# A change to a kernel

A Trainium2 kernel in Tile. Each change is traced through the code before it is run; then its result is given, and at the end why.

## The inputs

From the reference program:

~~~python
D_MODEL = 1024
BATCH = 1
SEQ = 2048
DEPTH = 1
GRID_W = 64
CTX_LEN = 256
D_MIX = D_MODEL
F_WIDTH = D_MIX // 4
N_FGROUPS = 4
FGROUP_DIM = F_WIDTH // N_FGROUPS
SSD_WIDTH = D_MIX - F_WIDTH
SSD_HEAD_DIM = 64
SSD_HEADS = SSD_WIDTH // SSD_HEAD_DIM
SSD_GROUPS = 4
HEADS_PER_GROUP = SSD_HEADS // SSD_GROUPS
D_STATE = 128
BC_WIDTH = SSD_GROUPS * D_STATE
CONV_DIM = SSD_WIDTH + 2 * BC_WIDTH
D_CONV = 7
CHUNK = 128
XBC_OFF = F_WIDTH + SSD_WIDTH
IN_WIDTH = XBC_OFF + CONV_DIM + 2 * SSD_HEADS
D_FF = -(-8 * D_MODEL // (3 * 256)) * 256
N_MOD = 6
EPS = 1e-6
kernel_name = 'fourier_ssd_hybrid_prefix_block'
_drawn_inputs = setup_inputs
def setup_inputs(seed: int = 0) -> dict:
    key = jax.random.key(seed)
    ks = jax.random.split(key, 24)
    nrm = lambda k, shape, fan_in: jax.random.normal(k, shape, jnp.float32) * fan_in ** -0.5
    gain = lambda k, n: 1.0 + 0.05 * jax.random.normal(k, (DEPTH, n), jnp.float32)
    dt0 = jnp.exp(jax.random.uniform(ks[10], (DEPTH, 2, SSD_HEADS), jnp.float32)
                  * (math.log(0.1) - math.log(0.001)) + math.log(0.001))
    return {
        'x': jax.random.normal(ks[0], (BATCH, SEQ, D_MODEL), jnp.float32),
        'c': jax.random.normal(ks[1], (BATCH, D_MODEL), jnp.float32),
        'ctx': jax.random.normal(ks[2], (BATCH, CTX_LEN, D_MODEL), jnp.float32),
        'c_ctx': jax.random.normal(ks[3], (D_MODEL,), jnp.float32),
        'w_ada': nrm(ks[4], (DEPTH, D_MODEL, N_MOD * D_MODEL), D_MODEL),
        'b_ada': 0.01 * jax.random.normal(ks[5], (DEPTH, N_MOD * D_MODEL), jnp.float32),
        'g_pre_mix': gain(ks[6], D_MODEL),
        'g_post_mix': gain(ks[7], D_MODEL),
        'g_pre_ffn': gain(ks[8], D_MODEL),
        'g_post_ffn': gain(ks[9], D_MODEL),
        'w_in': nrm(ks[11], (DEPTH, D_MODEL, IN_WIDTH), D_MODEL),
        'conv_w': nrm(ks[12], (DEPTH, CONV_DIM, D_CONV), D_CONV),
        'conv_b': 0.01 * jax.random.normal(ks[13], (DEPTH, CONV_DIM), jnp.float32),
        'dt_bias': dt0 + jnp.log(-jnp.expm1(-dt0)),
        'a_log': jnp.log(jax.random.uniform(ks[14], (DEPTH, 2, SSD_HEADS), jnp.float32, 1.0, 16.0)),
        'd_skip': 1.0 + 0.1 * jax.random.normal(ks[15], (DEPTH, SSD_HEADS), jnp.float32),
        'g_ssd': gain(ks[16], SSD_WIDTH),
        'w_out': nrm(ks[17], (DEPTH, D_MIX, D_MODEL), D_MIX),
        'w_gate': nrm(ks[18], (DEPTH, D_MODEL, D_FF), D_MODEL),
        'w_up': nrm(ks[19], (DEPTH, D_MODEL, D_FF), D_MODEL),
        'w_down': nrm(ks[20], (DEPTH, D_FF, D_MODEL), D_FF),
    }
def setup_inputs(seed=0):
    import zlib
    import numpy as np
    out = dict(_drawn_inputs(seed))
    spreads = {}
    factors = {'ctx': 5.439, 'c_ctx': 3.494, 'b_ada': 3.351, 'conv_b': 8.0, 'd_skip': 27.769}
    for name, (base, spread) in spreads.items():
        noise = np.random.default_rng([zlib.crc32(name.encode()), seed]).standard_normal(out[name].shape)
        drawn = base * np.exp(spread * noise) if base else spread * noise
        out[name] = __import__('jax').numpy.asarray(drawn.astype(out[name].dtype))
    for name, factor in factors.items():
        out[name] = (out[name] * factor).astype(out[name].dtype)
    return out
~~~

## The kernel

This version passes the check below. Parts that the changes do not touch are left out, as marked.

~~~python
import heapq
import math
from contextlib import ExitStack
from types import SimpleNamespace
import numpy as np
import concourse.bass as bass
import concourse.tile as tile
from concourse import mybir
from concourse._compat import with_exitstack
F32 = mybir.dt.float32
F32R = mybir.dt.float32r
BF16 = mybir.dt.bfloat16
# ... lines 13 to 15 left out
PSUM = bass.MemoryType.PSUM
DRAM = bass.MemoryType.DRAM
P = 128
D = 1024
# ... lines 20 to 26 left out
XB, BB, CB, ZB = 6, 4, 4, 6
# ... lines 28 to 61 left out
class Pace:
# ... lines 63 to 74 left out
    def start(self, gen, delay=0.0):
        chain = SimpleNamespace(gen=gen, done=False, t=self.now + delay)
        self.push(chain)
        return chain
# ... lines 79 to 81 left out
    def step(self, chain):
        self.t = chain.t
        wait = next(chain.gen, self)
        chain.done = wait is self
        chain.t = self.t + (0.0 if chain.done else wait or 0.0)
        self.t = self.now
    def due(self):
        while self.heap and self.heap[0][0] <= self.now:
            chain = heapq.heappop(self.heap)[2]
            if not chain.done:
                self.step(chain)
                if not chain.done:
                    self.push(chain)
    def drain(self, *chains, until=lambda: False):
        self.forced += 1
        for chain in chains:
            while not chain.done and not until():
                issued = self.issued
                self.step(chain)
                if self.issued == issued and not chain.done and self.heap:
                    other = heapq.heappop(self.heap)[2]
                    if not other.done:
                        if other is not chain:
                            self.step(other)
                        if not other.done:
                            self.push(other)
        self.forced -= 1
class Paced:
    def __init__(self, engine, name, pace):
        self.engine, self.name, self.pace, self.table = engine, name, pace, None
    def __getattr__(self, op):
        issue = getattr(self.engine, op)
        def call(out, *args, **kw):
# ... lines 115 to 120 left out
            elif self.name == "ACT":
# ... lines 122 to 125 left out
            elif self.name == "DVE":
# ... lines 127 to 133 left out
def fourier_ssd_block(ctx, tc, a):
    nc = tc.nc
    pace = Pace()
    V, S, G, T = (Paced(e, n, pace) for e, n in
# ... lines 138 to 155 left out
    wp = ctx.enter_context(tc.tile_pool(name="wp", bufs=2))
# ... lines 157 to 160 left out
    px = pxs.enter_context(tc.tile_pool(name="px", bufs=2, space=PSUM))
# ... lines 162 to 164 left out
        return px.tile([P, 2, 512], F32, tag="y", name="y", bufs=1)
    def bank():
        return px.tile([P, 512], F32, tag="a", name="a")
    def act(slot, dt=F32R, shape=(P, KD, 512)):
# ... lines 169 to 172 left out
        raw = wp.tile(shape, F32, tag="raw", name="raw", bufs=4)
        dma(raw, src)
        return raw
    def wparts(raw, shape, engine=V, first=None, pool=wp, tags=("hi", "lo")):
# ... lines 177 to 179 left out
        engine.tensor_tensor(lo, raw, hi.bitcast(F32), op=ALU.subtract)
# ... lines 181 to 183 left out
    def rsqrt_steps(ssq, n, scale, out):
# ... lines 185 to 188 left out
        G.tensor_tensor(y, ms, mhalf[:, 0:n], op=ALU.pow)
        out.append(y)
        yield
    def rsqrt_cols(ssq, n, scale):
        out = []
        for _ in rsqrt_steps(ssq, n, scale, out):
            pass
        return out[0]
    def steps(gen, n=99):
        for _ in range(n):
            if next(gen, 0) == 0:
                return
# ... lines 201 to 211 left out
    def load_rows(pool, src, tags=("xt",) * 4):
        xt = []
        for t, rows in enumerate(src):
            xx = pool.tile([P, D], F32, tag=tags[t], name="xt", bufs=4 if tags[t] == "xt" else 2)
            dma(xx, rows)
            xt.append(xx)
        return xt
    def norm_steps(pool, xt, junk="v"):
# ... lines 220 to 226 left out
        for _ in rsqrt_steps(ssq[:, 0:n], n, 1.0 / D, rs):
# ... lines 228 to 231 left out
    def modulate_steps(pool, xt, hi, lo, scol, shcol, psum, tags=("v",), share=False, ks=range(KD)):
        n = len(xt)
        w = n * P
        for k in ks:
# ... lines 236 to 241 left out
            (G if share and k % 4 in (1, 2) else V).tensor_tensor(lo[:, k, 0:w], v[:, 0:w], hi[:, k, 0:w].bitcast(F32),
                                                        op=ALU.subtract)
            yield
    def section_rows(sec, i=0):
# ... lines 246 to 271 left out
    wa = [[act(t, F32, (P, 4, 2, 512)) for _ in range(2)] for t in "BC"]
    def ada_load(half, kb):
        src = w_ada[kb * P : (kb + 1) * P, 0 : 2 * D].rearrange("p (q h c) -> h p q c", q=2, h=2)
        dma(wa[half][kb // 4][:, kb % 4], src[half])
# ... lines 276 to 279 left out
    def ada_block(half, kb):
        if kb == 0:
            pa[half] = pair()[:, 0, 0:256]
        for n in range(4):
            w = wa[half][kb // 4][:, kb % 4, n // 2, n % 2 * 256 : (n % 2 + 1) * 256]
            T.matmul(pa[half][32 * n : 32 * n + 32], c32[:, kb, :], w, start=kb == 0, stop=kb == KD - 1)
    def mod_columns(half, mrow):
# ... lines 287 to 290 left out
        ks = slice(4 * half, 4 * half + 4)
# ... lines 292 to 298 left out
    def ada_steps():
        for i in range(4):
            acc = g_.tile([P, D], F32, tag="adacc", name="adacc", bufs=1)
            for kb in range(KD):
                wa = wp.tile([P, D], F32, tag="raw", name="adaw", bufs=4)
# ... lines 304 to 310 left out
                else:
                    S.activation(wa, wa, AF.Copy, scale=ccol[:, kb : kb + 1])
                    G.tensor_tensor(acc, acc, wa, op=ALU.add)
                yield 2.0
            br = wp.tile([1, D], F32, tag="raw", name="br", bufs=4)
# ... lines 316 to 323 left out
                gr = wp.tile([1, D], F32, tag="raw", name="gr", bufs=4)
# ... lines 325 to 338 left out
    xtok_d = [scratch(f"xtok{h}", [8 if h < 2 else 2, P, XB * P]) for h in range(3)]
    btok_d = [scratch(f"btok{h}", [8 if h < 2 else 2, P, BB * P]) for h in range(3)]
    bT_d = [scratch(f"bT{h}", [BB, P, HALF]) for h in range(2)]
    cT_d = [scratch(f"cT{h}", [CB, P, HALF]) for h in range(2)]
# ... lines 343 to 346 left out
    def project_step(ps, w, acts, i, k):
        (hi, lo), (xh, xl, n) = w, acts
        for j, (wt, xx) in enumerate(((hi, xh), (hi, xl), (lo, xh))):
            T.matmul(ps[:, i, 0:n], wt[:, k, :], xx[:, k, 0:n], start=k == 0 and j == 0, stop=k == KD - 1 and j == 2)
    held = {"m": [], "y": []}
    read, places = set(), [0, 3]
    def vacate(tag):
        b = held[tag].pop(0)
        pace.drain(chains[b], until=lambda: b in read)
    def place(bi):
# ... lines 357 to 360 left out
        held[tag].append(bi)
        return pair() if tag == "y" else mm()
    def project(bi, w, acts, half=None, beside=None):
        ps = place(bi)
        for i, act_i in enumerate(acts):
            for k in range(KD):
                project_step(ps, w, act_i, i, k)
                if beside and i == 1 and k > 0:
                    steps(beside, 1)
                if k == 5 and act_i[2] == 512:
                    pace.window = pace.window is not None
                pace.due()
            pace.window = pace.window and False
            if half and i == 0:
                half()
        return ps
    def dt_section(acts, sec, ps, done):
# ... lines 378 to 380 left out
        for i, (xh, xl, n) in enumerate(acts):
            for k in range(KD):
                full = (w48[:, k, :], xh[:, k, 0:n], 48)
                part = (w48[:, k, 0:24], xl[:, k, 0:n], 24)
                for j, (wt, xx, m) in enumerate((full, part) if k == 0 else (part, full)):
                    T.matmul(ps[0:m, i, 0:n], wt, xx, start=k == 0 and j == 0, stop=k == KD - 1 and j == 1)
        if len(acts) > 1:
# ... lines 388 to 390 left out
        done()
# ... lines 392 to 411 left out
        V.tensor_tensor(z, u, z, op=ALU.mult)
        yield
        V.tensor_tensor(u, z, z, op=ALU.mult)
# ... lines 415 to 426 left out
        V.tensor_tensor(v3(da), v3(dt), b24(aneg), op=ALU.mult)
        yield
        ps = bank()
# ... lines 430 to 456 left out
    def conv(ps, n, row, j, res, done):
# ... lines 458 to 460 left out
        convs.append(acc)
# ... lines 462 to 473 left out
        convs.pop(0)
        done()
        S.activation(acc, acc, AF.Silu)
        res.append(acc)
# ... lines 478 to 489 left out
    def column_block(kind, j, sec, ps, done):
# ... lines 491 to 493 left out
        if kind == "x":
            yield from conv(ps, n, row, j, res, done)
            yield from to_tokens(res[0], n, xtok_d[sec], j)
        elif kind == "B":
            yield from conv(ps, n, row, XB + j, res, done)
# ... lines 499 to 501 left out
        elif kind == "C":
            yield from conv(ps, n, row, XB + BB + j, res, done)
            put(cT_d[sec][j], res[0])
        elif kind == "z":
            sz = g_.tile([P, HALF], F32, tag="tok", name="sz")
            S.activation(sz, ps, AF.Silu)
            done()
            put(szT_d[sec][j], sz)
            last_sz[:] = [sz]
        elif kind == "u":
            uf = g_.tile([P, HALF], F32, tag="tok", name="uf")
            S.copy(uf, ps)
            done()
            put(ufT_d[sec][j], uf)
    off = {"u": UF0, "z": Z0, "x": X0, "B": B0, "C": C0}
# ... lines 517 to 520 left out
    def weighted(ci, d, xt):
        xd = g_.tile([P, NH * HD], F32, tag="xd", name="xd", bufs=1)
        G.tensor_tensor(heads(xd), heads(xt), hb(scs[:, ci, d * NH : (d + 1) * NH]), op=ALU.mult)
        return xd
    def chunk_state(ci, d, xd, bt, h_prev, h, ahead=None):
        es = slice(d * NH, (d + 1) * NH)
        if h_prev is not None:
            G.tensor_tensor(heads(h), heads(h_prev), hb(hdec[:, ci, es]), op=ALU.mult)
# ... lines 529 to 549 left out
        sec, i = (2, c - NCH) if c >= NCH else divmod(c, 8)
        xt = g_.tile([P, NH * HD], F32, tag="l_x", name="l_x")
        dma(xt, xtok_d[sec][i])
        bt = g_.tile([P, BB * P], F32, tag="l_b", name="l_b")
        dma(bt, btok_d[sec][i])
        return xt, bt
    def scan_steps(sec):
        if sec == 2:
            x0, b0 = load_tok(NCH)
            x1, b1 = load_tok(NCH + 1)
            yield 5.0
            xd = weighted(NCH, 0, x0)
            hf, hstate["f"] = new_h(), new_h()
            xd = yield from chunk_state(NCH, 0, xd, b0, None, hf, (NCH + 1, 0, x1))
            xd = yield from chunk_state(NCH + 1, 0, xd, b1, hf, hstate["f"], (NCH + 1, 1, x1))
            h = g_.tile([P, NH * HD], F32, tag="dtp", name="hc", bufs=1)
            xd = yield from chunk_state(NCH + 1, 1, xd, b1, None, h, (NCH, 1, x0))
            yield from chunk_state(NCH, 1, xd, b0, h, h)
            dma(hbfin_d, h)
            return
        c0, end = 8 * sec, min(NCH - 1, 8 * sec + 8)
        toks = {c0: load_tok(c0)}
        yield 5.0
        xd = weighted(c0, 0, toks[c0][0])
        for c in range(c0, end):
            dma(hin_d[c], hstate["f"])
            ahead = None
            if c + 1 < end:
                toks[c + 1] = load_tok(c + 1)
                ahead = c + 1, 0, toks[c + 1][0]
            h = new_h()
            xd = yield from chunk_state(c, 0, xd, toks.pop(c)[1], hstate["f"], h, ahead)
            hstate["f"] = h
        if end < c0 + 8:
            dma(hin_d[end], hstate["f"])
# ... lines 585 to 588 left out
    def butterfly(dst, src, pool, form=lambda t: t):
        s = pool[:, 0:2, :]
        d = pool[:, 2:4, :]
        G.tensor_tensor(d, src[:, 0:2, :], src[:, 2:4, :], op=ALU.subtract)
# ... lines 593 to 595 left out
        half = (lambda t, i: t[:, i]) if len(s0.shape) > 2 else (lambda t, i: t[:, i * P : (i + 1) * P])
        V.tensor_tensor(dst(0), s0, s1, op=ALU.add)
        V.tensor_tensor(dst(2), s0, s1, op=ALU.subtract)
        V.tensor_tensor(half(dst(1), 0), half(d0, 0), half(d1, 1), op=ALU.add)
        V.tensor_tensor(half(dst(1), 1), half(d0, 1), half(d1, 0), op=ALU.subtract)
        V.tensor_tensor(half(dst(3), 0), half(d0, 0), half(d1, 1), op=ALU.subtract)
        V.tensor_tensor(half(dst(3), 1), half(d0, 1), half(d1, 0), op=ALU.add)
        yield
    def fourier_steps():
        tt = act("B", F32, (P, 4, 4, 256))
        wk = act("B", F32, (P, 16, 256))
# ... lines 607 to 611 left out
        for j in range(4):
            va, sd = (g_.tile([P, 4, 256], F32, tag="xt", name="va", bufs=4) for _ in range(2))
# ... lines 614 to 623 left out
            for ps_ in ((1, 2), (3,)) if j else ():
                turned = []
                for i, p in enumerate(ps_):
# ... lines 627 to 630 left out
                    turned.append((xx, tm, tn, math.sin(th)))
# ... lines 632 to 636 left out
        fo = [[g_.tile([P, HALF], F32, tag="xt", name="fo", bufs=4) for _ in range(2)] for _ in range(2)]
# ... lines 638 to 661 left out
                V.tensor_tensor(st[p][:, :, 1, :, 0], x[:, :, 1], y[:, :, 1], op=ALU.subtract)
                V.tensor_tensor(st[p][:, :, 0, :, 32], x[:, :, 1], y[:, :, 1], op=ALU.add)
                V.tensor_tensor(st[p][:, :, 1, :, 32], y[:, :, 0], x[:, :, 0], op=ALU.subtract)
            yield 0.3
            for p in group_:
                for fb in range(2):
                    ps = bank()
                    for q in range(4):
                        for i in range(2):
                            T.matmul(ps[:, q * P : (q + 1) * P], st[p][:, q, i, 2 * fb : 2 * fb + 2, :].rearrange("p g f -> p (g f)"),
                                     kfs[p][:, q, i, :], start=i == 0, stop=i == 1)
                    for h in range(2):
                        S.copy(fo[fb][h].rearrange("p (l q r) -> p r q l", q=4, r=4)[:, p],
                               ps.rearrange("p (q h l) -> p h q l", q=4, h=2)[:, h])
                    yield
        for fb in range(2):
            for h in range(2):
# ... lines 679 to 691 stand in the diff
    blocks += [cl[0], z_[0], cl[1], z_[1], cl[2], cl[3]] + z_[2:]
    def modulated(sec, xt, slot, *how):
        s = 1 if sec == 2 else 0
# ... lines 695 to 707 stand in the diff
    NJ = NF // 2
    GATE_UP = (w_gate, w_up)
    TOGETHER = ((0, 0), (0, NJ - 1), (1, 0))
    def sequence(p, j):
        if (p, j) in TOGETHER:
            return [(m, i) for i in (0, 4, 2, 1, 3, 6, 5) for m in range(2)]
        return [(m, i) for m in range(2) for i in range(7)]
    stream = [("a", p, j, m, i) for p in range(2) for j in range(NJ) for m, i in sequence(p, j)]
    stream += [("d", p, i, f, None) for p in range(2) for i in range(7) for f in range(NJ)]
    quads, sums, ready = {}, {}, {}
    pos = [0, 0]
    quarters, last_use = [], {}
    for n, (kind, p, j, m, i) in enumerate(stream):
        if kind == "a":
            for h in {0: (0,), 1: (0, 1), 2: (0,), 3: ()}.get(i, (1,)):
                if (j + NJ * p, m, h) not in last_use:
                    quarters.append((j + NJ * p, m, h))
# ... lines 725 to 731 left out
    def weight_block(j, m, i):
# ... lines 733 to 737 left out
        if i == 1:
            s1, s2 = (ta[0].tile([P, 4, P], F32, tag="ws", name="ws", bufs=4) for _ in range(2))
            G.tensor_tensor(s1, quad(j, m, 1, 0), quad(j, m, 1, 1), op=ALU.add)
            G.tensor_tensor(s2, s1, quad(j, m, 0, 0), op=ALU.subtract)
# ... lines 742 to 744 left out
        if i == 2:
            s = ta[0].tile([P, 4, P], F32, tag="ws", name="ws", bufs=4)
            G.tensor_tensor(s, quad(j, m, 0, 0), quad(j, m, 1, 0), op=ALU.subtract)
        else:
            s = sums.pop(key)[1]
            G.tensor_tensor(s, quad(j, m, 0, 1), s, op=ALU.subtract)
        return s
    ta = []
    def make(kind, p, j, m, i):
        if kind == "d":
# ... lines 755 to 765 left out
    SHARE = (("A", (11, 0), (11, 1)), ("A", (21, 0), (21, 1)), ("q", (11, 2), (22, 2)), ("B", (21, 2), (12, 2)),
             ("C", (12, 0), (12, 1)), ("B", (22, 0), (22, 1))), \
            (("C", (11, 0), (11, 1)), ("A", (12, 0), (12, 1)), ("B", (11, 2), (12, 2)), ("A", (22, 0), (22, 1)),
             ("q", (22, 2), (21, 2)), ("B", (21, 0), (21, 1)))
    wblock = {}
    def qslot(shape, dt=F32):
        return ff.p3.tile(list(shape), dt, tag="q", name="slot")
    def down_load(p, blk, g):
        tag, *share = next(e for e in SHARE[p] if (blk, g) in e)
# ... lines 775 to 780 left out
        k, c = blk // 10 - 1, blk % 10 - 1
        dma(wblock[p, (blk, g)][:, 0:n], w_down[:, k, 4 * g : 4 * g + n, c * 512 : (c + 1) * 512])
# ... lines 783 to 787 left out
            n = min(2, NJ - 2 * f2)
            raw = wp.tile([P, 2, 512], F32, tag="raw", name="hraw", bufs=4)
            dma(raw[:, 0:n], hgate_d[p][f2][:, 0:n, PIECE[ORDER[p][i]]])
            hraw[pi, f2] = raw
            hpos[0] += 1
    def down_parts(p, i, f):
        hpos[1] = (7 * p + i) * ((NJ + 1) // 2) + f // 2
        hidden_loads(3 if f % 2 == 0 else 2)
        def block(b):
            return wblock[p, (b, f // 4)][:, f % 4]
        def temp():
            return ta[0].tile([P, 512], F32, tag="ws", name="wt", bufs=4)
        def sub(engine, out, x, y):
            engine.tensor_tensor(out, x, y, op=ALU.subtract)
            return out
        i_ = ORDER[p][i]
        if i_ in (1, 5):
            src = block(11)
# ... lines 806 to 812 stand in the diff
        else:
            src = sub(G, temp(), block(11), block(22))
            V.tensor_tensor(src, src, block(21), op=ALU.add)
        w = wp.tile([P, 2, 512], F32R, tag=("hi", "lo")[pos[1] % 2], name="wd")
        S.copy(w[:, 0], src)
        sub(V, w[:, 1], src, w[:, 0].bitcast(F32))
        raw = hraw[7 * p + i, f // 2][:, f % 2]
        tag, bufs = (("xt", 2), ("sg", 3))[pos[1] // 2 % 2]
        h = ta[0].tile([P, 2, 512], F32R, tag=tag, name="hd", bufs=bufs)
        S.copy(h[:, 0], raw)
        sub(V, h[:, 1], raw, h[:, 0].bitcast(F32))
        return w, h
    def fetch(n):
        while pos[1] < min(pos[0] + n, len(stream)):
            ready[pos[1]] = make(*stream[pos[1]])
            pos[1] += 1
    def next_w():
        fetch(4)
        pos[0] += 1
        return ready.pop(pos[0] - 1)
    x2_d = [scratch(f"x2{c}", [P, D]) for c in range(NCH)]
# ... lines 834 to 836 left out
    def chunk_loads(c, fourier=True):
# ... lines 838 to 840 left out
        ch.xt, ch.bt = load_tok(c)
# ... lines 842 to 845 left out
        ch.cT = g_.tile([P, CB, P], F32, tag="l_cT", name="l_cT")
# ... lines 847 to 856 left out
    def gate_load(ch):
# ... lines 858 to 860 left out
        if last_sz:
            dma(ch.sz[:, 0 : ZB - 1, :], src[:, 0 : ZB - 1, :])
            S.copy(ch.sz[:, ZB - 1, :], last_sz.pop()[:, i * P : (i + 1) * P])
        else:
            dma(ch.sz, src)
    def decay_loads(ch):
# ... lines 867 to 869 left out
        for g in range(NG):
            ab = g_.tile([P, 2, HPG, P], F32, tag="xt", name="ab", bufs=4)
            for d in range(2):
                dma(ab[:, d], av[d, g * HPG : (g + 1) * HPG].partition_broadcast(P))
            ch.ab.append(ab)
    def fourier_split(ch):
# ... lines 876 to 878 left out
        G.tensor_tensor(ch.yl[:, 0:2, :], ch.fch, ch.yh[:, 0:2, :].bitcast(F32), op=ALU.subtract)
    def state_prep(ch):
        ch.h = hs["b"]
        if ch.c > 0:
            ch.xd = weighted(ch.c, 1, ch.xt)
            hs["b"] = new_h()
            G.tensor_tensor(heads(hs["b"]), heads(ch.h), hb(hdec[:, ch.c, NH:]), op=ALU.mult)
    def scores(ch):
        ps = bank()
# ... lines 888 to 910 left out
        ps = pair()
# ... lines 912 to 928 left out
    def skip_terms(ch):
# ... lines 930 to 932 left out
        V.tensor_tensor(dq, dq, dsk, op=ALU.add)
        yield
        xq = g_.tile([P, NH * HD], F32, tag="xd", name="xq", bufs=1)
        G.tensor_tensor(heads(xq), heads(ch.xt), hb(dq), op=ALU.mult)
        yield
        V.tensor_tensor(ch.offb, ch.offb, xq, op=ALU.add)
# ... lines 939 to 964 left out
    def outputs_mm(ch):
        ch.yT = pair().rearrange("p a b -> p (a b)")
        for o in (ch.off, ch.offb):
            for j in range(XB):
# ... lines 969 to 988 left out
    def out_mm(ps, ch, ks, n, of=None):
        of = of or ks
        for k in ks:
            for j, (a_, w_) in enumerate(((ch.yh, wo_hi[n]), (ch.yl, wo_hi[n]), (ch.yh, wo_lo[n]))):
# ... lines 993 to 1000 left out
            ch.o = wp.tile([P, D], F32, tag="raw", name="o", bufs=4)
        S.copy(ch.o, ch.pf.rearrange("p a b -> p (a b)"))
    def group_norm(ch):
        ps = bank()
# ... lines 1005 to 1018 left out
            ch.xr = wp.tile([P, D], F32, tag="raw", name="xr", bufs=4) if ch.c > 2 else g_.tile([P, D], F32, tag="acc", name="xr")
# ... lines 1020 to 1067 left out
    def chunk_step(c, ch, nx, pv):
# ... lines 1069 to 1084 left out
        if third:
            third_sum(xf, third.pop())
        fourier_mm(ch)
        steps(wo_rest.pop() if wo_rest else idle)
# ... lines 1089 to 1095 left out
        if pv:
            mix_scale(pv)
            residual(pv, G)
# ... lines 1099 to 1104 left out
        ch.py = mm()
        out_mm(ch.py, ch, range(2, KD), 0)
        md = idle
        if c + 2 in TILE_AT:
            t = TILE_AT.index(c + 2)
            steps(prep.pop(t))
            md = tile_modulate(t, normed.pop(t), xf, lambda: mm().rearrange("p a b -> p (a b)"), KD)
# ... lines 1112 to 1123 left out
        if c + 2 in TILE_AT:
            third.append(t)
        if c in TILE_AT:
            t = TILE_AT.index(c)
            prep[t] = tile_norm(t, PAIRS[0], xf, *((wp, "raw", 4) if t % 2 else (g_, "acc", 2)))
            next(prep[t])
        out_mm(ch.py, ch, range(2 + EARLY, KD), 1, range(2, KD))
    def last_step(ch, pv):
# ... lines 1132 to 1139 left out
        if third:
            third_sum(xf, third.pop())
        quad_load()
        fourier_mm(ch)
        ch.py = mm()
# ... lines 1145 to 1148 left out
        raw = wp.tile([P, 2, 512], F32, tag="raw", name="wo", bufs=4)
        dma(raw, w_out[2 * kp * P : 2 * (kp + 1) * P, n * 512 : (n + 1) * 512].rearrange("(k p) c -> p k c", p=P))
        return raw
    def load_wo(n, slot):
        wo_hi.append(act(slot))
        wo_lo.append(act(slot))
        if n == 0:
            wo_raw.append(wo_load(0, 0))
            yield 4.0
        for kp in range(KD // 2):
            if n == 0 and kp + 1 < KD // 2:
                wo_raw.append(wo_load(0, kp + 1))
            raw = wo_raw.pop(0)
            for kk in range(2):
                k = 2 * kp + kk
                g = ones[:, 0:1] if k < 2 else gssd[:, k - 2 : k - 1]
                S.activation(wo_hi[n][:, k, :], raw[:, kk, :], AF.Copy, scale=g)
                V.scalar_tensor_tensor(wo_lo[n][:, k, :], raw[:, kk, :], g, wo_hi[n][:, k, :].bitcast(F32),
                                       ALU.mult, ALU.subtract)
                yield 1.5
# ... lines 1169 to 1191 left out
    acts = {0: [(hi0, lo0, 512)]}
    first = range(4)
    with tc.manual_schedule(engines=ordered):
        mrow = g_.tile([P, 256], F32, tag="l_b", name="mrow")
# ... lines 1196 to 1207 left out
        for k in range(KD):
# ... lines 1209 to 1216 left out
            if k in (1, 5):
                steps(split(k // 5, G))
# ... lines 1219 to 1223 left out
        dtraw = g_.tile([P, KD, 24], F32, tag="l_x", name="dtraw")
# ... lines 1225 to 1233 left out
        def modulate0(k):
# ... lines 1235 to 1237 left out
            (G if k % 2 else V).tensor_tensor(lo0[:, k], v, hi0[:, k].bitcast(F32), op=ALU.subtract)
        pz = [mm(), mm()]
        nm1, nm2 = norm_steps(g_, xt1, "sc"), norm_steps(g_, xt2, "sc")
        for bi in first:
            for k in range(4):
# ... lines 1243 to 1245 left out
                if q in (3, 5):
                    steps(split(q // 2 + 1, (V, G)[q // 4], pool=g_, tags=("u", "acc")))
                if q > 11:
                    modulate0(q - 8)
                project_step(pz[bi % 2], wq[bi], acts[0][0], bi // 2, k)
# ... lines 1251 to 1253 left out
                    mrow = g_.tile([P, 256], F32, tag="l_b", name="mrow")
# ... lines 1255 to 1268 left out
        (a01, m01), (a02, m02) = modulated(0, xt1, "B", *how), modulated(2, xt2, "C", *how)
        acts[0].append(a01)
        acts[2] = [a02]
        def gates(bi, i):
            sz = g_.tile([P, 512], F32, tag="l_b", name="sz")
            S.activation(sz, pz[bi % 2][:, bi // 2, :], AF.Silu)
            put(szT_d[0][bi][:, i * 512 : (i + 1) * 512], sz)
        for bi in first:
            for k in range(4, KD):
# ... lines 1278 to 1282 left out
                project_step(pz[bi % 2], wq[bi], acts[0][0], bi // 2, k)
            gates(bi, 0)
        pz = [mm(), mm()]
        for bi in first:
            for k in range(KD):
# ... lines 1288 to 1294 left out
                project_step(pz[bi % 2], wq[bi], acts[0][1], bi // 2, k)
# ... lines 1296 to 1298 left out
        pace.t = pace.now
        for e in pace.busy:
            pace.busy[e] = pace.now
        ada = pace.start(ada_steps(), 10.0)
        chains, splits, scan, prep1, begun = {}, {}, {}, {}, {}
        nblk = len(blocks)
        plain = [bi for bi in range(nblk) if blocks[bi][0] != "dt"]
        nth = {bi: i for i, bi in enumerate(plain)}
        def after(bi, n):
            i = nth[bi] + n
            return plain[i] if i < len(plain) else nblk
        def section_chain(i, slot_free):
            xt = load_rows(g_, section_rows(1, i))
            yield 7.0
            yield from norm_steps(g_, xt, "sc")
            yield from when(slot_free, ())
            hi, lo = act("CA"[i]), act("CA"[i])
            acts[1].append((hi, lo, 512))
            chain = [pace.start(modulate_steps(g_, xt, hi, lo, scc[:, 0, :], shc[:, 0, :], bank, ("v",), True, range(o, KD, 2)))
                     for o in range(2)]
            yield from when(lambda: all(c.done for c in chain), ())
        def when(ready, gen):
            while not ready():
                yield 0.5
# ... lines 1323 to 1328 stand in the diff
            pace.drain(*live[:-1])
            two = after(bi, 2)
            brief = two < nblk and any(blocks[b][2] == 2 for b in (after(bi, 1), two))
            splits[two] = pace.start(split(two, *((V, V) if brief and blocks[two][2] != 2 else (V,) if brief else (G,))))
            chains[bi] = pace.start(column_block(kind, j, sec, ps.rearrange("p a b -> p (a b)"), lambda: read.add(bi)))
        def late_steps():
            fourier_load(pend[0])
            decay_loads(pend[0])
            yield from when(lambda: hasattr(pend[0], "sc"), weights(pend[0]))
        late = []
        acts[1] = []
        splits[5], splits[6] = pace.start(iter(())), pace.start(split(6))
        first1 = min(b for b in plain if blocks[b][2] == 1)
        bi = 4
        while bi < nblk:
            kind, j, sec = blocks[bi]
            if kind == "dt":
                pace.drain(*[chains[b] for b in chains if blocks[b][0] == "dt"])
                if sec == 0:
                    pace.drain(scan[2])
                chains[bi] = pace.start(dt_section(acts[sec], sec, place(bi), lambda bi=bi: read.add(bi)))
                pace.due()
                bi += 1
                continue
# ... lines 1353 to 1361 stand in the diff
                b1 = after(bi, 1)
                want(after(bi, 3))
                pz = [place(bi), place(b1)]
                pace.drain(splits[b1])
                for i, b in ((0, bi), (0, b1), (1, bi), (1, b1)):
                    if i == 1 and b == bi:
                        pace.drain(prep1[1])
                    for k in range(KD):
                        project_step(pz[b - bi], wq[b], acts[1][i], i, k)
                        pace.due()
# ... lines 1372 to 1378 stand in the diff
                pace.window = None
                pace.drain(ada)
                pace.drain(*[chains[b] for b in chains if blocks[b][0] != "z"], scan[1])
                places[1] = 1
                vacate("y")
                begin_outputs()
                pend.append(chunk_loads(NCH - 1, False))
                front = pace.start(chunk_front(pend[0]), 5.0)
                wts = pace.start(when(lambda: fnet.done, late_steps()), 1.0)
            if bi == plain[-2]:
                pace.hurry = True
                pace.drain(*late)
                wo_raw.extend(wo_load(1, kp) for kp in range(KD // 2))
            if bi == plain[-1]:
                pace.due()
# ... lines 1394 to 1407 stand in the diff
        pace.drain(chains[plain[-1]], chains[plain[-2]])
        wo_rest.append(wo1)
        post_mix_rows()
        xf = [act("A", F32) for _ in range(2)]
        ch, pv = pend[0], None
        gate_load(ch)
        nx = chunk_loads(NCH - 2)
        ff = SimpleNamespace()
        def feed_forward(ch, r1):
            gs.close()
            ff.p3 = ctx.enter_context(tc.tile_pool(name="p3", bufs=3, reuse_waits="tile"))
            ta.append(ctx.enter_context(tc.tile_pool(name="ta", bufs=2, reuse_waits="tile")))
            ff.x = xs0 = Blocks(xf)
            xs0.parts(0)
            fetch(1)
            steps(r1)
            xs0.parts(4)
            rows = ff.p3.tile([P, 4, D], F32, tag="q", name="rows")
# ... lines 1426 to 1432 left out
        def slot(i):
            tag = "qBBCqqC"[i]
            if tag == "q":
                return ff.p3.tile([P, 2, 4, 512], F32R, tag="q", name="slot")
            return act(tag, F32R, (P, 2, 4, 512))
        def mbank(tag):
            return ff.pac.tile([P, 512], F32, tag=tag, name="m" + tag, bufs=1)
        class Blocks:
            def __init__(self, xf):
                self.xf, self.slots = xf, {}
            def parts(self, i):
                x1, x2 = self.xf
                b11, b21, b12, b22 = x1[:, 0:4], x1[:, 4:8], x2[:, 0:4], x2[:, 4:8]
                if i == 1:
                    V.tensor_tensor(b11, b11, b12, op=ALU.add)
                elif i == 3:
                    V.tensor_tensor(b12, b22, b11, op=ALU.subtract)
                elif i == 5:
# ... lines 1451 to 1455 left out
        def gate_up(p, blocks, step, last):
            late = idle
            for j in range(NJ):
# ... lines 1459 to 1464 left out
                st = [SimpleNamespace(b={}) for _ in range(2)]
                for m, i in sequence(p, j):
# ... lines 1467 to 1470 left out
                    w, x = next_w(), blocks.slots[i]
                    for k in range(4):
                        for n, (wi, xi) in enumerate(((0, 0), (0, 1), (1, 0))):
                            T.matmul(ps, w[:, wi, k, :], x[:, xi, k, :], start=i < 4 and k == 0 and n == 0,
                                     stop=k == 3 and n == 2, skip_group_check=i > 3)
                    if i in (3, 4) and m == 0 and sg is None:
                        sg = [ta[0].tile([P, 2, 512], F32, tag="sg", name="sg", bufs=3) for _ in range(2)]
# ... lines 1478 to 1480 left out
                    elif i in (1, 2):
# ... lines 1482 to 1486 left out
                    else:
# ... lines 1488 to 1494 left out
                        else:
# ... lines 1496 to 1499 left out
                            else:
# ... lines 1501 to 1505 left out
                                (V if together or i == 6 else G).tensor_tensor(out, out, c, op=ALU.mult)
                    if j == NJ - 1 and m == 1:
                        last(i)
                    if (m, i) == (0, 2):
                        steps(late)
                    step()
                    yield
                late = hidden(p, j, sg, j == NJ - 1)
                next(late)
            steps(late)
        def hidden(p, j, sg, last):
            (a11, a21), (a12, a22) = ((sg[r][:, 0], sg[r][:, 1]) for r in range(2))
            s = ta[0].tile([P, 4, 512], F32, tag="hs", name="hs", bufs=1)
            e = V if last else G
            e.tensor_tensor(s[:, 0], a21, a22, op=ALU.add)
            e.tensor_tensor(s[:, 1], s[:, 0], a11, op=ALU.subtract)
            G.tensor_tensor(s[:, 2], a11, a21, op=ALU.subtract)
            G.tensor_tensor(s[:, 3], a12, s[:, 1], op=ALU.subtract)
# ... lines 1524 to 1538 left out
        ff.pac = pas.enter_context(tc.tile_pool(name="pac", bufs=1, space=PSUM, reuse_waits="tile"))
        xs0 = ff.x
        def prepare():
            for t in range(8):
                for _ in tile_norm(t, PAIRS[1], xf1, ta[0], "xt", 2):
                    yield
                yield
                for _ in tile_modulate(t, normed.pop(t), xf1, lambda: mbank("t"), 4):
# ... lines 1547 to 1550 left out
        def beside(n=2):
# ... lines 1552 to 1559 left out
        run = gate_up(0, xs0, beside, last0)
        steps(run, 1)
        xs0.parts(2)
        steps(run, 1)
        xs0.parts(1)
        steps(run, 3)
        xs0.parts(3)
        steps(run, 1)
        r2 = mix_out(pv, ta[0], "u")
        steps(run, 1)
        xs0.parts(6)
        steps(r2)
        steps(run, 1)
        mix_scale(pv)
        residual(pv, V)
        steps(run, 1)
        xs0.parts(5)
    xf1 = [act("A", F32) for _ in range(2)]
    xs1 = Blocks(xf1)
    pre[0] = prepare()
    steps(run, 999)
# ... lines 1581 to 1589 left out
    gffn = [ta[0].tile([P, 512], F32, tag="u", name="gffn", bufs=4) for _ in range(2)]
    for n in range(2):
        dma(gffn[n], mods_d[3][:, n * 512 : (n + 1) * 512].rearrange("a d -> (a d)").partition_broadcast(P))
    half = [slice(0, 512), slice(512, D)]
    def squares(src, sq, t, n):
        jk = ta[0].tile([P, 512], BF16, tag="u", name="jk", bufs=4)
        S.activation(jk, src, AF.Square, accum_out=sq[:, t, n : n + 1])
    def rows_load(p, r):
        ff.x2 = act("C", F32, (P, 4, D))
        b = PAIRS[p][r]
        for t in range(4):
            dma(ff.x2[:, t], x2_d[4 * b + t])
    def finish(p, r, o, sq):
        ss = ta[0].tile([P, 4], F32, tag="fss", name="fss", bufs=2)
        V.tensor_tensor(ss, sq[:, :, 0], sq[:, :, 1], op=ALU.add)
        rs = []
        for _ in rsqrt_steps(ss, 4, 1.0 / D, rs):
            yield
        for t in range(4):
# ... lines 1609 to 1615 stand in the diff
    def finish_last(p, o, sq, acc):
        b = PAIRS[p][0]
        for t in range(4):
            sq1 = ta[0].tile([P, 1], F32, tag="fsq1", name="fsq1", bufs=4)
            jk = ta[0].tile([P, 512], BF16, tag="u", name="jk", bufs=4)
            S.activation(jk, acc[t], AF.Square, accum_out=sq1)
            ss = ta[0].tile([P, 1], F32, tag="fss1", name="fss1", bufs=4)
            V.tensor_tensor(ss, sq[:, t, 1:2], sq1, op=ALU.add)
            rq = []
            run = rsqrt_steps(ss, 1, 1.0 / D, rq)
            steps(run, 1)
            y = wp.tile([P, D], F32, tag="raw", name="y", bufs=4)
            V.tensor_tensor(y[:, half[0]], acc[t], gffn[0], op=ALU.mult)
            steps(run)
            rows = out_d[(4 * b + t) * P : (4 * b + t + 1) * P, :]
            for n in (1, 0):
                yh, oh, x2 = y[:, half[n]], (o[:, t, half[1]] if n else y[:, half[0]]), ff.x2[:, t, half[n]]
                if t < 2 or (t == 2 and n):
                    S.activation(yh, oh, AF.Copy, scale=rq[0])
                    G.tensor_tensor(yh, yh, x2, op=ALU.add)
                else:
                    V.scalar_tensor_tensor(yh, oh, rq[0], x2, ALU.mult, ALU.add)
                if t > 1:
                    dma(rows[:, half[n]], yh)
# ... lines 1640 to 1642 left out
        at = {}
# ... lines 1644 to 1652 left out
    def down(p, prev):
        at, rows = schedule(p)
        order = ORDER[p]
        run = prev
        for pos_, i in enumerate(order):
            begin, keep = i in (1, 6, 7, 5), i in (2, 4, 3)
            if begin:
                banks = [pb.tile([P, 512], F32, tag="b", name="b") for _ in range(4)]
                if i == 1:
                    first = banks
            acc = first if i == 2 else banks
            end = p == 1 and pos_ == 6
            tail = 4 if end else 2
            f = 0
            while f < NJ:
                m = tail if f == NJ - tail else 1
                ws = [next_w() for _ in range(m)]
                for t in range(4):
                    for df, (w, h) in enumerate(ws):
                        for n, (hi_, wi) in enumerate(((0, 0), (1, 0), (0, 1))):
                            T.matmul(acc[t], h[:, hi_, t * P : (t + 1) * P], w[:, wi], start=begin and f == 0 and n == 0,
                                     stop=f + df == NJ - 1 and n == 2, skip_group_check=keep)
# ... lines 1675 to 1681 stand in the diff
            steps(run)
            run = idle
            if i == 1:
                ff.o1 = qslot((P, 4, D))
                sq1, sq2 = (ta[0].tile([P, 4, 2], F32, tag="fsq", name="fsq", bufs=3) for _ in range(2))
            if i == 7:
                ff.o2 = qslot((P, 4, D))
            if end:
                return finish_last(p, ff.o1, sq1, acc)
            for t in range(4):
                u1, u2 = ff.o1[:, t, half[1]], ff.o2[:, t, half[1]] if hasattr(ff, "o2") else None
                ps = acc[t]
                if i == 1:
                    S.copy(u1, ps)
                elif i == 6:
                    V.tensor_tensor(u1, u1, ps, op=ALU.add)
                elif i == 7:
                    V.tensor_tensor(u2, u1, ps, op=ALU.add)
                elif i == 4:
                    c = ff.o2[:, t, half[0]]
                    V.tensor_tensor(c, u1, ps, op=ALU.add)
                    squares(c, sq2, t, 0)
                elif i == 5:
                    V.tensor_tensor(u2, u2, ps, op=ALU.add)
                    squares(u2, sq2, t, 1)
                elif i == 3:
# ... lines 1708 to 1711 left out
                else:
                    c = ff.o1[:, t, half[0]]
                    S.copy(c, ps)
                    squares(c, sq1, t, 0)
            if i == 5:
                run = finish(p, 1, ff.o2, sq2)
        return finish(p, 0, ff.o1, sq1)
# ... lines 1719 to 1723 left out
def kernel(**inputs):
# ... lines 1725 to 1729 left out
    for name in _INS + list(consts):
        arr = np.ascontiguousarray(consts[name] if name in consts else inputs[name])
        arrays[f"in_{name}_dram"] = arr
        args[name] = nc.dram_tensor(f"in_{name}_dram", arr.shape, mybir.dt.from_np(arr.dtype), kind="ExternalInput").ap()
    args["out"] = nc.dram_tensor("out_0_dram", (1, SEQ, D), F32, kind="ExternalOutput").ap()
# ... lines 1735 to 1738 left out
~~~

## The check

Each version is built for the chip and then run in the instruction-level simulator with its race detector on. The run must end, and the outputs must be finite and agree with the reference within bounds. A version can fail by a data race, a semaphore race, a deadlock, NaN or inf, wrong values, a read of memory that it has not written, or a refusal by the build. The simulator fills memory that was never written with NaN and refuses most reads of bytes that still belong to an earlier tile. Tile gives a tile its slot at its first write; tiles of one tag take their slots in the order in which the code first writes them, while other ready work may be reordered; a deadlock over slots is found when the kernel is built. The race detector takes semaphore waits and drains, with what follows from them, as order. Queue order serves between TensorE's matmuls and transposes, except in the row-tile case below; on another engine it does not order a compute instruction's write after an earlier compute instruction's read, whatever the distance. It also counts as data races, when nothing orders them, two engines on one PSUM bank and 32-partition quadrant, reads included; two matmuls from different row tiles of one tiling mode into one bank and quadrant; and two Pool instructions in which different Q7 cores both read or both write the same 16 partitions, the cores being counted from each operand's start partition. A wait on an engine's compute instruction covers its earlier compute instructions. Most reads of SBUF or PSUM bytes last written under another tensor's name are refused, padding included.

## Change 1, to the kernel above

~~~diff
--- before.py
+++ after.py
@@ -679,13 +679,11 @@
                 put(fT_d[fb][:, h * HALF : (h + 1) * HALF], fo[fb][h])
     def group(kind, sec):
         return [(kind, j, sec) for j in range({"z": ZB, "u": 2, "x": XB, "B": BB, "C": CB}[kind])]
-    c_, light = group("B", 2) + group("x", 2), group("z", 0)[4:] + group("u", 0)
+    light, cl = group("z", 0)[4:] + group("u", 0), group("C", 0)
     blocks = group("z", 0)[:4] + [("dt", 0, 2)]
-    for i, blk in enumerate(light + group("B", 0)):
-        blocks += c_[i : i + 1] + [blk]
-    blocks += c_[8:]
-    x_ = group("x", 0)
-    blocks += x_[:5] + [("dt", 0, 0)] + x_[5:] + group("C", 0)
+    for i, (kind, j, _) in enumerate(group("B", 0) + group("x", 0)):
+        blocks += [(kind, j, 2), (kind, j, 0)] + (light[i // 2 : i // 2 + 1] if i % 2 else [])
+    blocks += cl[:2] + [("dt", 0, 0)] + cl[2:]
     u_, b_, x_, z_ = group("u", 1), group("B", 1), group("x", 1), group("z", 1)
     cl = group("C", 1)
     blocks += u_ + [("dt", 0, 1)] + b_ + x_
@@ -695,13 +693,17 @@
         hi, lo = act(slot), act(slot)
         return (hi, lo, len(xt) * P), modulate_steps(g_, xt, hi, lo, scc[:, s, :], shc[:, s, :], *how)
     wraw, wq = {}, {}
+    def shared(bi):
+        return bi > 0 and blocks[bi - 1][0] != "dt" and blocks[bi] == (*blocks[bi - 1][:2], 0) and blocks[bi - 1][2] == 2
     def want(bi):
-        if bi < len(blocks) and blocks[bi][0] != "dt":
+        if bi < len(blocks) and blocks[bi][0] != "dt" and not shared(bi):
             kind, j, sec = blocks[bi]
             c0 = off[kind] + j * P
             wraw[bi] = wload(w_in[:, :, c0 : c0 + P], [P, KD, P])
     def split(bi, *engines, **where):
-        if bi in wraw:
+        if bi < len(blocks) and shared(bi):
+            wq[bi] = wq[bi - 1]
+        elif bi in wraw:
             wq[bi] = wparts(wraw.pop(bi), [P, KD, P], *engines, **where)
         yield
     PAIRS = ((3, 2), (1, 0))
@@ -806,7 +808,7 @@
         elif i_ in (2, 3):
             src = block({2: 21, 3: 22}[i_])
         elif i_ == 6:
-            sub(G, block(11), block(12), block(11))
+            sub(V if p else G, block(11), block(12), block(11))
             src = sub(V, temp(), block(22), block(11))
         elif i_ == 7:
             src = sub(G, temp(), block(22), block(12))
@@ -1323,6 +1325,9 @@
             yield from gen
         def settled(kinds, sec):
             return all(b in chains and chains[b].done for b in range(2, nblk) if blocks[b][0] in kinds and blocks[b][2] == sec)
+        def ready_to_scan(sec):
+            dt_done = any(chains[b].done for b in chains if blocks[b] == ("dt", 0, sec))
+            return settled("xB", sec) and dt_done and (sec == 2 or scan[2].done)
         def finish_block(bi, ps):
             kind, j, sec = blocks[bi]
             live = [chains[b] for b in plain if b in chains and not chains[b].done and (blocks[b][2] == 2) == (sec == 2)]
@@ -1353,9 +1358,9 @@
             want(after(bi, 2))
             pace.drain(splits[bi])
             pace.now = max(pace.now, splits[bi].t)
-            if (kind, j, sec) == ("x", 1, 0):
+            if (kind, j, sec) == ("x", XB - 1, 0):
                 prep1[0] = pace.start(section_chain(0, lambda: True))
-            if (kind, j, sec) == ("C", 0, 0):
+            if (kind, j, sec) == ("C", CB - 1, 0):
                 pace.drain(prep1[0])
                 prep1[1] = pace.start(section_chain(1, lambda: 1 in begun))
             if bi == first1:
@@ -1372,7 +1377,7 @@
                     if i == 1:
                         finish_block(b, pz[b - bi])
                 fnet = pace.start(when(lambda: settled("u", 1), fourier_steps()))
-                late.append(pace.start(when(lambda: fnet.done, load_wo(0, "B"))))
+                late.append(pace.start(when(lambda: fnet.done and ada.done, load_wo(0, "B"))))
                 bi += 2
                 continue
             if bi == plain[-3]:
@@ -1394,14 +1399,14 @@
                 pace.drain(fnet, front, wts)
                 wo1 = load_wo(1, "C")
             if after(bi, 1) == first1:
-                ps = project(bi, wq.pop(bi), acts[sec], lambda: begun.update({1: True}))
+                ps = project(bi, wq[bi], acts[sec], lambda: begun.update({1: True}))
             elif bi == plain[-1]:
-                ps = project(bi, wq.pop(bi), acts[sec], beside=wo1)
+                ps = project(bi, wq[bi], acts[sec], beside=wo1)
             else:
-                ps = project(bi, wq.pop(bi), acts[sec])
+                ps = project(bi, wq[bi], acts[sec])
             finish_block(bi, ps)
             if kind == "x" and j == XB - 1:
-                scan[sec] = pace.start(when(lambda sec=sec: settled("xB", sec), scan_steps(sec)), 8.0)
+                scan[sec] = pace.start(when(lambda sec=sec: ready_to_scan(sec), scan_steps(sec)), 8.0)
             bi += 1
         fourier_split(pend[0])
         pace.window = None
@@ -1609,7 +1614,7 @@
             for n in range(2):
                 oh = o[:, t, half[n]]
                 V.scalar_tensor_tensor(oh, oh, rs[0][:, t : t + 1], gffn[n], ALU.mult, ALU.mult)
-                G.tensor_tensor(oh, oh, ff.x2[:, t, half[n]], op=ALU.add)
+                V.tensor_tensor(oh, oh, ff.x2[:, t, half[n]], op=ALU.add)
                 yield
         b = PAIRS[p][r]
         dma(out_d[4 * b * P : 4 * (b + 1) * P, :].rearrange("(t p) d -> p t d", p=P), o)
@@ -1675,7 +1680,7 @@
                 for ff_ in range(f, f + m):
                     if (pos_, ff_) in at:
                         down_load(*at[pos_, ff_])
-                    steps(run, 2)
+                    steps(run, 1)
                     if (pos_, ff_) in rows:
                         rows_load(p, rows[pos_, ff_])
                 f += m
~~~

### Trace

1. The hunks, in order.
 - Block list: sections 2 and 0 of each B and x block become neighbours; `light` follows every second pair; `dt` of section 0 moves between C blocks.
 - `shared`, `want`, `split`: the section-0 twin reuses `wq[bi - 1]` (tags `hi`/`lo`, two slots in `wp`) and loads no `raw`.
 - `down_parts`, `i_ == 6`: Pool becomes VectorE for `p == 1`.
 - `ready_to_scan`: new guard for the scans.
 - `prep1` starts move to x5 and C3 (act tags C, A, `xt`).
 - `load_wo(0, "B")` also waits for `ada` (tag `raw`).
 - `wq.pop` becomes `wq[bi]`; the scan start uses the guard.
 - `finish`: the add moves to VectorE; `steps(run, 2)` becomes `steps(run, 1)`.

2. Block list by hand. Indices 0-3 are z0..z3 and 4 is dt(2). Then i=0 gives 5=B0/2, 6=B0/0; i=1 gives 7=B1/2, 8=B1/0, 9=z4. Four B plus six x gives ten pairs; `light` has z4, z5, u0, u1, inserted at i=1, 3, 5, 7, while i=9 slices an empty list. So 5..28 hold 24 blocks, with x5/2 at 27 and x5/0 at 28. C0, C1 are 29, 30, dt(0) is 31, C2, C3 are 32, 33, and u0/1, u1/1 are 34, 35. No block is lost. `cl` is reassigned only after its use. The number of places before `first1` is unchanged, and `project_step(pz[b - bi]...)` still sees b1 - bi = 1.

3. Is each `wq[bi]` set before it is read? `splits[5]` is `iter(())`, so `wq[5]` must already be made; its creation is in left-out lines. `split(6)` tests `shared(6)`: (B,0,2) then (B,0,0), true, so `wq[6] = wq[5]`. At bi=5, `want(7)` loads raw and `finish_block(5)` starts `split(7)`. At bi=6, `want(8)` skips and `finish_block(6)` starts `split(8)`, which needs `wq[7]`. Chain 7 was pushed at an earlier `now` and sits earlier in the heap, where `due` and `drain` take chains by time; `split` does all its work in its first step. So 7 sets `wq[7]` before 8 reads it. Last pair: 27 is started by `finish_block(26)`, or whichever plain block is two earlier, 28 one later. After 28, `shared` is false: C blocks have no section-2 neighbour and section 1 fails the `0` test. Without `pop`, the dictionary entries merely linger.

4. Can a `hi`/`lo` slot be needed while a later-issued matmul still reads it? The writes are for 5, 7, 9, 10 and on. Tile 9 is split after `finish_block(7)` and takes the slot of 5, whose last readers, block 6's matmuls, are issued already. Tile 10 is split after `finish_block(8)` and takes the slot of 7, whose last readers are block 8's. At any split of `two`, only the weights of `after(bi, 1)` and `two` are still wanted. If bi+1 is a twin, it has bi's weights, which still makes two tiles. No slot cycle arises. If `split(5)` used other tags in left-out lines, its placement cannot be checked here.

5. Act slots for section 1. `section_chain(0, ...)` starts at 28, before `project(28)`, and takes `act("C")`, which holds section 2's activations. Their last column reader is block 27, already issued; dt(2) started at 4 and `pace.due()` stepped it. `drain(prep1[0])` then comes at 33, before `section_chain(1)`, so the four `xt` slots are free in code order. The latter takes `act("A")` after `1 in begun`. `after(33, 1) == first1`, so that update runs after block 33 finishes its i=0 pass, the last read of A by a column block. dt(0) at 31 also reads A; its matmuls stand without a printed yield between them and are stepped by `pace.due()` at 31. At `first1`, `pace.drain(prep1[1])` precedes `acts[1][1]`, while `acts[1][0]` was appended earlier. The order of the appends is kept.

6. Scans. `scan[2]` begins after 27 and waits for B and x of section 2 and dt(2). `scan[0]` begins after 28 and waits for dt(0), still unstarted. Is this a Python-level hang? At 31 the code drains the dt chains present, then `scan[2]`; when a step issues nothing, `drain` steps another chain from the heap, so block 27's chain completes and `scan[2]` can go. It does not need dt(0), since with `sec == 2` the only dt block that the guard asks for is dt(2). Thereafter dt(0) starts, and 36 drains it. `scan[0]` then has `scs` and `hdec` written before it reads them, and `scan[2].done` guarantees `hstate["f"]` and that the `l_x`/`l_b` tiles are finished with. Tag `dtp`, one slot, is used by `hc` in `scan[2]`; the drain before dt(0) keeps that order.

7. Does `scan[0]` finish before `scan[1]` reads `hstate["f"]`? `ready_to_scan(1)` does not ask. `scan[1]` starts after x5 of section 1, about ten 1024-column blocks after 36, each of 48 matmuls of 512 columns. Eight chunk states of a few Pool operations should fit by time. This is an ordering by pace, not a closed line; it stays a small risk.

8. Do interleaved convolutions exhaust the `acc` slots? `finish_block` drains all but one live chain of each section class, as for the former interleaving of x/2 with B/0. The guard around `convs.append(acc)` is in left-out lines. Nothing printed shows a third writer ahead of an older reader, and the new neighbours differ only in kind.

9. `load_wo` waiting for `ada.done`: `ada` is drained at `plain[-3]`, and `late` is drained at `plain[-2]`. `fnet` needs nothing from `late`, so there is no circle.

10. `sub(V if p else G, block(11), block(12), block(11))`: all SBUF fp32 on partitions 0-127, exact in-place; the two inputs share a start quadrant, so the Trainium skill's hang condition for VectorE does not hold. The next V operation reads the result under Tile's tracking. The add in `finish` is likewise legal.

11. `steps(run, 1)`: NJ = 11, so a position gives eleven steps. `finish` needs eight plus a few from `rsqrt_steps`; the printed `steps(run)` after the f loop ends it. The danger is that `finish` reads `ff.x2` at step time, and `rows_load` rebinds it. `finish(p, 1)` runs in the position after i=5 and `finish(0, 0)` in position 0 of p=1. If `schedule` placed a rows load inside those spans before `finish`'s last read of `ff.x2`, values would be wrong. Those lines are left out; the printed lines show no such overlap. The new o1 is taken after `steps(run)`.

12. Weighing: no certain fault was found. The riskiest new access is the twin's read of shared weights, closed by `splits` order and `pace.drain(splits[bi])`. Next come the later `ff.x2` reads, resting on an unseen schedule, then scan order by pace. The forecast is that the version passes.

Verdict before the run: it passes the check (chance of passing: 77 in 100).

### Result

The version passed the check. It also gave the right result on a Trainium2 chip.

## Why change 1 passed

A near version deadlocked:

~~~text
DeadlockException: Deadlock detected!
Tile gr_4838 (needed by I-4839, InstDMACopy from kernel.py::325) is waiting for a slot of tag 'raw' of pool 'wp' (bufs=4); all of that tag's slots are held by br_4820, raw_4782, wo_4754, wo_4816.
Tile ab_5431 (needed by I-5432, InstDMACopy from kernel.py::875) is waiting for a slot of tag 'xt' of pool 'g' (bufs=4); all of that tag's slots are held by ab_5089, ab_5092, ab_5095, ab_5098.
Tile off_5607 (needed by I-5608, InstDMACopy from kernel.py::858) is waiting for a slot of tag 'u' of pool 'g' (bufs=2); all of that tag's slots are held by off_5072, off_5387.
[cut]
~~~

From that version to this one:

~~~diff
--- before.py
+++ after.py
@@ -1378,5 +1378,5 @@
                         finish_block(b, pz[b - bi])
                 fnet = pace.start(when(lambda: settled("u", 1), fourier_steps()))
-                late.append(pace.start(when(lambda: fnet.done, load_wo(0, "B"))))
+                late.append(pace.start(when(lambda: fnet.done and ada.done, load_wo(0, "B"))))
                 bi += 2
                 continue
~~~

The easiest place to break was tag `raw` of pool `wp`, four slots shared by several chains. `ada_steps` takes `adaw`, then `br` and `gr` from it; `load_wo` takes `wo` tiles, and issues `wo_load(0, kp + 1)` before the readers of the tile it already holds. The near version lets `load_wo(0, "B")` start on `fnet.done` alone. Its message says that `gr_4838` waits while `br_4820`, `raw_4782`, `wo_4754` and `wo_4816` hold all four slots. Two of those belong to `wo`, one to the very chain that wants `gr`.

The only differing line adds `ada.done`, so `ada_steps` has issued every `br` and `gr` before this chain's first `wo`. That adds no circle: `pace.drain(ada)` stands at `plain[-3]`, `pace.drain(*late)` at `plain[-2]`, and the later `wo_load(1, kp)` follows that drain. The full cycle is not printed; the `ab` and `off` waits are likely further parts of the same stall. The unguarded line stood in the earlier passing kernel too; likely its block order and pacing kept the two chains apart. The rule comes from the message and the code: a tag's slots are finite and taken in code order.

The trace in hindsight. The forecast was right. Step 9 is the step that decided it: it showed that the new wait closes no circle, but never counted the `raw` slots that the wait protects, so the pass was reached without the main risk. Step 12 put the shared weights first instead.

Step 3 is false at "27 is started by finish_block(26)": `two = after(bi, 2)` is 27 at block 25 and 28 at block 26, so only the step's alternative, the plain block two earlier, is right.

The result settles, for this build, the doubts of steps 7 and 11: the order of `scan[0]` before `scan[1]`, and the `ff.x2` reads. Steps 3, 4, 8 and 11 rested partly on left-out lines, and step 7 on an estimate of pace.

To carry over. When a change reorders paced chains that share a pool tag, count the slots each chain can hold while it still needs another, and find the line that keeps a newly started chain out until the older one has taken its last tile.
